# A change to a kernel

A Trainium2 kernel in Tile. Each change is traced through the code before it is run; then its result is given, and at the end why.

## The inputs

From the reference program:

~~~python
D_MODEL = 1024
BATCH = 1
SEQ = 512
DEPTH = 1
PLE_DIM = 256
EPS = 1e-6
NEG_INF = -1e30
N_Q_HEADS = 8
N_KV_HEADS = 2
HEAD_DIM = 64
Q_PER_KV = N_Q_HEADS // N_KV_HEADS
WINDOW = 128
BLOCK = 128
LRU_WIDTH = D_MODEL
LRU_BLOCKS = 8
LRU_BLOCK_DIM = LRU_WIDTH // LRU_BLOCKS
CONV_WIDTH = 4
LRU_C = 8.0
PEER_HEADS = 8
PEER_KEYS = 128
PEER_N_EXPERTS = PEER_KEYS * PEER_KEYS
PEER_QDIM = 256
PEER_HALF = PEER_QDIM // 2
PEER_TOPK = 16
PEER_CHUNK = 128
Q_W = N_Q_HEADS * HEAD_DIM
KV_W = N_KV_HEADS * HEAD_DIM
SPLIT_POINTS = (Q_W, Q_W + KV_W, Q_W + 2 * KV_W, Q_W + 2 * KV_W + LRU_WIDTH,
                Q_W + 2 * KV_W + 2 * LRU_WIDTH, Q_W + 2 * KV_W + 2 * LRU_WIDTH + D_MODEL)
IN_WIDTH = Q_W + 2 * KV_W + 2 * LRU_WIDTH + 2 * D_MODEL
kernel_name = "hybrid_swa_rglru_peer_block"
_drawn_inputs = setup_inputs
def setup_inputs(seed: int = 0) -> dict:
    key = jax.random.key(seed)
    ks = jax.random.split(key, 32)
    L, D = DEPTH, D_MODEL
    nrm = lambda k, shape, s: jax.random.normal(k, shape, jnp.float32) * s
    a0 = jax.random.uniform(ks[10], (L, LRU_WIDTH), jnp.float32, 0.9, 0.999)
    return {
        "x": nrm(ks[0], (BATCH, SEQ, D), 1.0),
        "p": nrm(ks[1], (L, BATCH, SEQ, PLE_DIM), 1.0),
        "norm_mix_g": 1.0 + nrm(ks[2], (L, D), 0.02),
        "w_in": nrm(ks[3], (L, D, IN_WIDTH), D ** -0.5),
        "attn_sink": nrm(ks[4], (L, N_Q_HEADS), 0.5),
        "conv_w": nrm(ks[5], (L, CONV_WIDTH, LRU_WIDTH), CONV_WIDTH ** -0.5),
        "conv_b": nrm(ks[6], (L, LRU_WIDTH), 0.02),
        "lru_wa": nrm(ks[7], (L, LRU_BLOCKS, LRU_BLOCK_DIM, LRU_BLOCK_DIM), LRU_BLOCK_DIM ** -0.5),
        "lru_ba": nrm(ks[8], (L, LRU_WIDTH), 0.02),
        "lru_wx": nrm(ks[9], (L, LRU_BLOCKS, LRU_BLOCK_DIM, LRU_BLOCK_DIM), LRU_BLOCK_DIM ** -0.5),
        "lru_bx": nrm(ks[11], (L, LRU_WIDTH), 0.02),
        "lru_lambda": jnp.log(a0) - jnp.log1p(-a0),
        "w_up_attn": nrm(ks[12], (L, Q_W, D), Q_W ** -0.5),
        "w_up_lru": nrm(ks[13], (L, LRU_WIDTH, D), LRU_WIDTH ** -0.5),
        "w_o": nrm(ks[14], (L, D, D), D ** -0.5),
        "norm_ffn_g": 1.0 + nrm(ks[15], (L, D), 0.02),
        "peer_wq": nrm(ks[16], (L, D, PEER_HEADS * PEER_QDIM), D ** -0.5),
        "peer_k1": nrm(ks[17], (L, PEER_KEYS, PEER_HALF), PEER_HALF ** -0.5),
        "peer_k2": nrm(ks[18], (L, PEER_KEYS, PEER_HALF), PEER_HALF ** -0.5),
        "peer_u": nrm(ks[19], (L, PEER_N_EXPERTS, D), D ** -0.5),
        "peer_v": nrm(ks[20], (L, PEER_N_EXPERTS, D), PEER_HEADS ** -0.5),
        "norm_ple_g": 1.0 + nrm(ks[21], (L, D), 0.02),
        "ple_w_gate": nrm(ks[22], (L, D, D), D ** -0.5),
        "ple_w_proj": nrm(ks[23], (L, PLE_DIM, D), PLE_DIM ** -0.5),
        "final_g": 1.0 + nrm(ks[24], (D,), 0.02),
    }
def setup_inputs(seed=0):
    import zlib
    import numpy as np
    out = dict(_drawn_inputs(seed))
    spreads = {}
    factors = {'norm_mix_g': 3.489,
     'attn_sink': 29.846,
     'lru_ba': 8.0,
     'lru_bx': 8.0,
     'norm_ple_g': 64.0,
     'final_g': 8.143,
     'conv_b': 3.363,
     'norm_ffn_g': 8.0}
    for name, (base, spread) in spreads.items():
        noise = np.random.default_rng([zlib.crc32(name.encode()), seed]).standard_normal(out[name].shape)
        drawn = base * np.exp(spread * noise) if base else spread * noise
        out[name] = __import__('jax').numpy.asarray(drawn.astype(out[name].dtype))
    for name, factor in factors.items():
        out[name] = (out[name] * factor).astype(out[name].dtype)
    return out
~~~

## The kernel

This version passes the check below. Parts that the changes do not touch are left out, as marked.

~~~python
import math
from contextlib import ExitStack
import concourse.bass as bass
import concourse.tile as tile
from concourse import mybir
# ... lines 6 to 11 stand in the diff
OP = mybir.AluOpType
AX = mybir.AxisListType
S, D = 512, 1024
NT = S // 128
KD = D // 128
EPS = 1e-6
NEG = -1e30
# ... lines 19 to 28 stand in the diff
IB = 4
@with_exitstack
def trunk_kernel(ctx: ExitStack, tc: tile.TileContext, x, xT, pT, small, sinkb, rows, w_in, w_ua, w_ul,
                 w_ab, w_o, w_q, k12, uT, vP, uN, w_pg, w_pp, out):
    nc = tc.nc
    G = ctx.enter_context(tc.tile_pool(name="glob", bufs=1))
    wsx = ExitStack()
    WS = wsx.enter_context(tc.tile_pool(name="wstream", bufs=2))
    DR = ctx.enter_context(tc.tile_pool(name="dram", bufs=1, space=bass.MemoryType.DRAM))
    PSUM = bass.MemoryType.PSUM
    ps_pool = [None]
    def bank(tag, bufs):
        return ps_pool[0].tile([128, 512], F32, name="b" + tag, tag=tag, bufs=bufs)
    def split(pool, src, n, tag, lo_eng=None, bufs=2):
        hi = pool.tile([128, n], F32R, name=tag + "h", tag=tag + "h", bufs=bufs)
        lo = pool.tile([128, n], F32R, name=tag + "l", tag=tag + "l", bufs=bufs)
        nc.scalar.activation(hi, src, AF.Copy)
        (lo_eng or nc.gpsimd).tensor_tensor(lo, src, hi.bitcast(F32), OP.subtract)
        return hi, lo
    def wload(src, lo_eng=None):
        raw = WS.tile([128, 1024], F32, name="wr", tag="wr", bufs=NWR)
        nc.sync.dma_start(raw, src)
        return split(WS, raw, 1024, "w", lo_eng)
    def mm3(ps, lh, ll, rh, rl, first, last):
        nc.tensor.matmul(ps, lh, rh, start=first, stop=False)
        nc.tensor.matmul(ps, lh, rl, start=False, stop=False)
        nc.tensor.matmul(ps, ll, rh, start=False, stop=last)
    sm = G.tile([128, 72], F32, name="sm")
    nc.scalar.dma_start(sm, small)
# ... lines 58 to 65 left out
    nc.vector.tensor_scalar(ident, iota, part, None, op0=OP.is_equal)
    def row_of(j):
        return bass.AP(tensor=rows.tensor, offset=rows.offset + j * D, ap=[[0, 128], [1, D]])
    def rstd_of(pool, srcs, tag, junks, parts=False):
# ... lines 70 to 73 left out
        if parts:
# ... lines 75 to 77 left out
            nc.vector.tensor_tensor(ssq, sq[0], sq[1], OP.add)
# ... lines 79 to 81 left out
        nc.vector.tensor_scalar(ms, ssq, 1.0 / D, EPS, op0=OP.mult, op1=OP.add)
        nc.vector.tensor_scalar(y, ms.bitcast(I32), 1, None, op0=OP.logical_shift_right)
        nc.vector.tensor_scalar(y, y, -1.0, float(0x5F3759DF), op0=OP.mult, op1=OP.add)
        yf = y.bitcast(F32)
        for c in (-3.0, -12.0, -768.0):
# ... lines 87 to 91 left out
            nc.vector.scalar_tensor_tensor(yf, t, c, yf, op0=OP.add, op1=OP.mult)
        nc.vector.tensor_scalar(o, yf, -1.0 / 8192, None, op0=OP.mult)
        return o
    def norm_tile(pool, src, row, xn, hi, lo, tag, pst):
        r = rstd_of(pool, [src], tag, [xn])
        nc.vector.scalar_tensor_tensor(xn, src, r, row, op0=OP.mult, op1=OP.mult)
        transposed(xn, hi, lo, pst)
    def transposed(xn, hi, lo, pst):
        for q in range(2):
            ps = bank(*pst)
# ... lines 102 to 104 left out
            o = slice(4 * q, 4 * q + 4)
            nc.scalar.activation(hi[:, o], pv, AF.Copy)
            nc.vector.tensor_tensor(lo[:, o], pv, hi[:, o].bitcast(F32), OP.subtract)
    wdram = DR.tile([128, TD // GRP, 128 * GRP], F32, name="wdram")
    hdram = DR.tile([NT, 128, D], F32, name="hdram")
    ppdram = DR.tile([NT, 128, D], F32, name="ppdram")
    gdram = DR.tile([KD, 2, 128, S], F32, name="gdram")
    pre = ExitStack()
    X = pre.enter_context(tc.tile_pool(name="xn", bufs=1))
    xh = X.tile([128, KD, S], F32R, name="xh")
    xl = X.tile([128, KD, S], F32R, name="xl")
    ath = X.tile([128, 4, S], F32R, name="ath")
    atl = X.tile([128, 4, S], F32R, name="atl")
    rech = X.tile([128, KD, S], F32R, name="rech")
    recl = X.tile([128, KD, S], F32R, name="recl")
    psa = pre.enter_context(tc.tile_pool(name="psa", bufs=1, space=PSUM))
    ps_pool[0] = psa
    PJ, AT, RI = ("pj", 3), ("at", 3), ("ri", 2)
    F_AT = {0: 6, 1: 3, 2: 3, 3: 3, 4: 1}
    plan = [("kqv", c) for c in range(6)]
    fill = [(c, j) for c in range(KD) for j in range(2)]
    for r in range(NT + 1):
        x0, x1, o0, o1 = 2 * r, 2 * r + 1, 2 * r - 2, 2 * r - 1
        n = F_AT[r]
        here = [("fill",) + fill.pop(0) for _ in range(n)]
# ... lines 130 to 166 left out
    def proj(ps):
        wh, wl = w_next()
# ... lines 169 to 171 left out
    with tc.tile_pool(name="xin", bufs=1) as XI:
# ... lines 173 to 196 left out
    with tc.tile_pool(name="att", bufs=1) as A, tc.tile_pool(name="lru", bufs=1) as L:
# ... lines 198 to 219 left out
        first = [bank(*PJ), bank(*PJ)]
# ... lines 221 to 235 left out
        ps = bank(*PJ)
# ... lines 237 to 239 left out
        ps = bank(*AT)
        for t in range(NT):
            ts = slice(t * 128, (t + 1) * 128)
# ... lines 243 to 269 left out
        def a_exp(n, i):
            _, kw, _, _ = kspan(n)
# ... lines 272 to 281 left out
        def a_pt(n, i):
            jp, g = divmod(i, 2)
            kb0, _, _, _ = kspan(n)
# ... lines 285 to 294 left out
        def a_out(n):
            kb0, _, tq, _ = kspan(n)
            pth, ptl = pts.pop(n)
            for g in range(2):
                po = bank(*AT)
# ... lines 300 to 340 left out
        def l_split(n):
            wr = L.tile([128, 256], F32, name="abr", tag="abr", bufs=2)
            nc.sync.dma_start(wr, w_ab[n])
            cs[n] = split(L, wr, 256, "ab", nc.vector) + split(L, xc[n], S, "c", nc.vector)
        def l_gates(n):
            wh, wl, ch, cl = cs.pop(n)
# ... lines 347 to 366 left out
        def l_scan(n):
# ... lines 368 to 370 left out
            nc.vector.tensor_tensor_scan(th, a, i, 0.0, OP.mult, OP.add)
        def l_gproj(n):
            pgs_[n] = bank(*PJ)
            proj(pgs_[n])
        def l_gelu(n):
            a, i, th = gt.pop(n)
            nc.scalar.activation(a, pgs_.pop(n), AF.Gelu_apprx_tanh)
            nc.vector.tensor_tensor(th, th, a, OP.mult)
            hsc[n] = th
        def l_rec(n):
            hs = hsc.pop(n)
            nc.scalar.activation(rech[:, n, :], hs, AF.Copy)
            nc.vector.tensor_tensor(recl[:, n, :], hs, rech[:, n, :].bitcast(F32), OP.subtract)
        def f_proj(c, j):
            ps = bank(*PJ)
            proj(ps)
            g = L.tile([128, S], F32, name="gf", tag="gf", bufs=2)
            nc.scalar.activation(g, ps, AF.Copy)
            nc.scalar.dma_start(gdram[c, j], g)
        run = {"l_proj": l_proj, "l_gproj": l_gproj, "fill": f_proj, "a_score": a_score, "a_exp": a_exp, "a_pt": a_pt,
               "a_out": a_out, "l_conv": l_conv, "l_split": l_split, "l_exp": l_exp, "l_scan": l_scan,
               "l_gelu": l_gelu, "l_rec": l_rec, "l_gates": l_gates}
        with tc.manual_schedule(engines={mybir.EngineType.Activation, mybir.EngineType.PE}):
            for op in plan[6:]:
                run[op[0]](*op[1:])
    R = ExitStack()
    M = R.enter_context(tc.tile_pool(name="mrg", bufs=1, side="right"))
    mh = M.tile([128, KD, S], F32R, name="mh")
    ml = M.tile([128, KD, S], F32R, name="ml")
# ... lines 400 to 402 left out
    with tc.tile_pool(name="mrgt", bufs=1) as MT:
        for c in range(KD):
            gt_ = MT.tile([128, 2, S], F32, name="gt", tag="gt", bufs=2)
            nc.sync.dma_start(gt_, gdram[c].rearrange("j p s -> p j s"))
            nc.scalar.activation(gt_, gt_, AF.Sigmoid)
            gs = [gt_[:, 0], gt_[:, 1]]
            raw = MT.tile([128, 512], F32, name="uar", tag="uar", bufs=2)
            nc.sync.dma_start(raw, w_ua[c])
            wh, wl = split(MT, raw, 512, "ua", nc.vector, bufs=1)
            pa = bank(*RI)
            for k in range(4):
                w = slice(k * 128, (k + 1) * 128)
                mm3(pa, wh[:, w], wl[:, w], ath[:, k, :], atl[:, k, :], k == 0, k == 3)
            wh, wl = w_next()
            pl = bank(*AT)
            for k in range(KD):
                w = slice(k * 128, (k + 1) * 128)
                mm3(pl, wh[:, w], wl[:, w], rech[:, k, :], recl[:, k, :], k == 0, k == KD - 1)
            nc.vector.tensor_tensor(gs[0], pa, gs[0], OP.mult)
            nc.vector.tensor_tensor(gs[1], pl, gs[1], OP.mult)
            nc.vector.tensor_tensor(gs[0], gs[0], gs[1], OP.add)
            nc.scalar.activation(mh[:, c, :], gs[0], AF.Copy)
            nc.vector.tensor_tensor(ml[:, c, :], gs[0], mh[:, c, :].bitcast(F32), OP.subtract)
    for t in range(NT):
        nc.scalar.dma_start(h_t[t], x[t * 128:(t + 1) * 128, :])
    pre.close()
    ctx_u = ExitStack()
    psu = ctx_u.enter_context(tc.tile_pool(name="psu", bufs=1, space=PSUM))
    psb = ExitStack()
    ps_pool[0] = psb.enter_context(tc.tile_pool(name="psb", bufs=1, space=PSUM))
    GB, HB = ("g", 4), ("h", 2)
    pos = [bank(*GB) for _ in range(NT)]
    for kp in range(4):
        wh, wl = wload(w_o[0, kp], nc.vector if kp % 2 else None)
        for kk in range(2):
            k = 2 * kp + kk
            w = slice(kk * 512, (kk + 1) * 512)
            for t in range(NT):
                ts = slice(t * 128, (t + 1) * 128)
                mm3(pos[t], mh[:, k, ts], ml[:, k, ts], wh[:, w], wl[:, w], k == 0, k == KD - 1)
    for t in range(NT):
        o = h_t[t][:, 0:512]
        nc.vector.tensor_tensor(o, pos[t], o, OP.add)
    for kp in range(4):
        raw = WS.tile([128, 1024], F32, name="wr", tag="wr", bufs=NWR)
        nc.sync.dma_start(raw, w_o[1, kp])
        rv = raw.rearrange("p (k c) -> p k c", k=2)
        o = slice(2 * kp, 2 * kp + 2)
        nc.scalar.activation(woh[:, o], rv, AF.Copy)
        nc.vector.tensor_tensor(wol[:, o], rv, woh[:, o].bitcast(F32), OP.subtract)
    DN = ExitStack()
    Q = DN.enter_context(tc.tile_pool(name="xn2", bufs=1))
    x2h = Q.tile([128, KD, S], F32R, name="x2h")
    x2l = Q.tile([128, KD, S], F32R, name="x2l")
    x2t = Q.tile([128, D], F32, name="x2t")
    with tc.tile_pool(name="nrm2", bufs=1) as T:
        row = T.tile([128, D], F32, name="row")
        nc.sync.dma_start(row, row_of(1))
        pr = T.tile([128, 2 * S], F32, name="pr")
        nc.scalar.dma_start(pr, pT)
        ph, pl = split(T, pr, 2 * S, "p", nc.vector, bufs=1)
        wpr = T.tile([128, 2 * D], F32, name="wpr")
        nc.scalar.dma_start(wpr, w_pp)
        wph, wpl = split(T, wpr, 2 * D, "wp", nc.vector, bufs=1)
        for t in range(NT):
            ts = slice(t * 128, (t + 1) * 128)
            ps = bank(*GB)
            for k in range(KD):
                mm3(ps, mh[:, k, ts], ml[:, k, ts], woh[:, k, :], wol[:, k, :], k == 0, k == KD - 1)
            o = h_t[t][:, 512:]
            nc.vector.tensor_tensor(o, ps, o, OP.add)
            nc.sync.dma_start(hdram[t], h_t[t])
            xn = x2t if t < NTG else T.tile([128, D], F32, name="hn", tag="hn", bufs=2)
            norm_tile(T, h_t[t], row, xn, x2h[:, :, ts], x2l[:, :, ts], "b", HB)
        for t in range(NT):
            for q in range(2):
                pp = bank(*GB)
                for k in range(2):
                    a = slice(k * S + t * 128, k * S + t * 128 + 128)
                    w = slice(k * D + q * 512, k * D + q * 512 + 512)
                    mm3(pp, ph[:, a], pl[:, a], wph[:, w], wpl[:, w], k == 0, k == 1)
                po = T.tile([128, 512], F32, name="po", tag="po", bufs=2)
                nc.scalar.activation(po, pp, AF.Copy)
                nc.sync.dma_start(ppdram[t, :, q * 512:(q + 1) * 512], po)
    R.close()
    actp = ctx.enter_context(tc.tile_pool(name="actp", bufs=1, side="right"))
    ug = actp.tile([128, 128], I32, name="ug")
    vg = actp.tile([128, 128], I32, name="vg")
# ... lines 491 to 498 stand in the diff
        for k in range(KD):
            c = slice(k * 128, (k + 1) * 128)
            mm3(ps, wh[:, c], wl[:, c], x2h[:, k, NTG * 128:], x2l[:, k, NTG * 128:], k == 0, k == KD - 1)
        u_gelu(e, ps)
    def u_gelu(e, ps):
        if AHEAD <= e < AHEAD + EXTRA:
            a = actx.tile([128, TD], F32, name="actx", tag="actx", bufs=EXTRA)
        else:
            a = actp.tile([128, TD], F32, name="act", tag="act", bufs=AHEAD)
        nc.scalar.activation(a, ps, AF.Gelu_apprx_tanh)
        acts[e] = a
    with tc.tile_pool(name="topk", bufs=1, side="right") as T:
        vals = T.tile([128, NT, 16, 16], F32, name="vals")
# ... lines 512 to 579 stand in the diff
                        c, w = L["cand"][:, h, :], L["cand2"][:, h, :]
                        nc.vector.max(top[t][:, h, 0:8], c)
                        nc.vector.max_index(posu[t][:, h, 0:8], top[t][:, h, 0:8], c)
                        nc.vector.match_replace(w, top[t][:, h, 0:8], c, -3.0e38)
# ... lines 584 to 641 stand in the diff
                    nc.vector.tensor_copy(vg, f)
                    return
# ... lines 644 to 656 stand in the diff
            t, q = NTG + n // 32, n % 32
            kind = PAT[n % len(PAT)]
            tr, trn = trs[t], trns[t]
            am = ams[n] = T2.tile([128, 4, 128], F32, name="am", tag="am" + kind, bufs=3 if kind == "P" else 2)
            for j, c in enumerate(range(4 * q, 4 * q + 4)):
                if kind == "A":
                    nc.scalar.activation(am[:, j, :], iota, AF.Abs, bias=trn[:, 0, c:c + 1])
                    nc.scalar.activation(am[:, j, :], am[:, j, :], AF.Relu, scale=trn[:, 1, c:c + 1],
                                         bias=tr[:, 2, c:c + 1])
                else:
                    (nc.vector if kind == "D" else nc.gpsimd).tensor_scalar(
                        am[:, j, :], iota, tr[:, 0, c:c + 1], tr[:, 2, c:c + 1], op0=OP.is_equal, op1=OP.mult)
        def b_make(n):
            t, q = NTG + n // 32, n % 32
            bm = bms[n] = T2.tile([128, 4, 128], F32, name="bm", tag="bm", bufs=4)
            nc.vector.tensor_tensor(bm, iota[:, None, :].to_broadcast([128, 4, 128]),
                                    trs[t][:, 1, 4 * q:4 * q + 4, None].to_broadcast([128, 4, 128]), OP.is_equal)
        def w_make(n):
            am, bm = ams.pop(n), bms.pop(n)
            pw = bank(*GB)
            for j in range(4):
                nc.tensor.matmul(pw[:, j * 128:(j + 1) * 128], am[:, j, :], bm[:, j, :], start=True, stop=True)
            tk = 4 * n
            if tk % GRP == 0:
                wst[0] = T2.tile([128, 128, GRP], F32, name="wst", tag="wst", bufs=2)
            o = tk % GRP
            nc.scalar.activation(wst[0][:, :, o:o + 4], pw.rearrange("p (t i) -> p i t", t=4), AF.Copy)
            if o + 4 == GRP:
                parts = [(0, IB), (IB, 128)] if n == NGRP - 1 else [(0, 128)]
# ... lines 686 to 724 stand in the diff
                for m in range(n, min(n + 7, NGRP)):
                    if m // 32 <= limit and m not in begun and m - n <= lead[PAT[m % len(PAT)]]:
                        begun.add(m)
                        a_make(m)
            nb = 0
            for n in range(NGRP):
                q, k = n % 32, n // 32
                have = k + (not later[k] and k + 1 < NTD)
                start(n, have)
# ... lines 734 to 743 stand in the diff
    psb.close()
    psy = ctx_u.enter_context(tc.tile_pool(name="psy", bufs=1, space=PSUM, reuse_waits="tile"))
    E = ctx.enter_context(tc.tile_pool(name="dense", bufs=1, side="right", reuse_waits="tile"))
    NG = 4
    def row_tile(name, tag, bufs):
        return E.tile([128, D], F32, name=name, tag=tag, bufs=bufs)
    vflat = vP.rearrange("a b d -> (a b) d")
    fetched = {}
    def g_fetch(j):
        src, idx, k = (uN, ug, j) if j < 128 else (vflat, vg, j - 128)
        b = row_tile("gb", "gb", NG)
        nc.gpsimd.indirect_dma_start(out=b, out_offset=None, in_=src,
                                     in_offset=bass.IndirectOffsetOnAxis(ap=idx[:, k:k + 1], axis=0))
        fetched[j] = b
    def g_use(j):
        b = fetched.pop(j)
        k = j % 128
        if j < 128:
            nc.vector.scalar_tensor_tensor(scr, b, 1.0, x2t, op0=OP.mult, op1=OP.mult, accum_out=dots[:, k:k + 1])
            if k == 127:
                nc.scalar.activation(cg, dots, AF.Gelu_apprx_tanh)
                nc.vector.tensor_tensor(cg, cg, gg, OP.mult)
        elif k == 0:
            nc.vector.tensor_scalar(yg, b, cg[:, 0:1], None, op0=OP.mult)
        else:
            nc.vector.scalar_tensor_tensor(yg, b, cg[:, k:k + 1], yg, op0=OP.mult, op1=OP.add)
    ys = [[psy.tile([128, 512], F32, name="y", tag="y", bufs=6) for _ in range(2)] for _ in range(NTD)]
    vs, vrs, hs, wts = {}, {}, {}, {}
    def wt_load(i):
        w = E.tile([128, TD // GRP, IB, GRP], F32, name="wt", tag="wt", bufs=2)
        nc.sync.dma_start(w.rearrange("p g i t -> p g (i t)"), wdram[:, :, i * IB * GRP:(i + 1) * IB * GRP])
        wts[i] = w
# ... lines 776 to 779 left out
    def v_split(e):
        vr = vrs.pop(e)
        vs[e] = split(E, vr, D, "v", nc.vector if e + AHEAD < 128 or e % 2 else nc.gpsimd)
    def h_make(e):
        a = acts.pop(e)
        hf = E.tile([128, TD], F32, name="hf", tag="hf", bufs=2)
        nc.vector.tensor_tensor(hf.rearrange("p (g t) -> p g t", t=GRP), a.rearrange("p (g t) -> p g t", t=GRP),
                                wts[e // IB][:, :, e % IB, :], OP.mult)
        hs[e] = split(E, hf, TD, "hx", nc.vector)
    def v_mm(e, t):
        (hh_, hl_), (vh, vl) = hs[e], vs[e]
        ts = slice(t * 128, (t + 1) * 128)
        for q in range(2):
            d = slice(q * 512, (q + 1) * 512)
            mm3(ys[t][q], hh_[:, ts], hl_[:, ts], vh[:, d], vl[:, d], e == 0, e == 127)
    def pw_load(c):
        raw = PW.tile([128, 1024], F32, name="wgr", tag="wgr", bufs=2)
        nc.sync.dma_start(raw, w_pg[c])
        nc.scalar.activation(wgh[:, c, :], raw, AF.Copy)
        nc.vector.tensor_tensor(wgl[:, c, :], raw, wgh[:, c, :].bitcast(F32), OP.subtract)
    def rate(e):
        return min(256, int(2.6 * (e + 1) - 1.4 * max(0, e + AHEAD - 127) - 1.3 * min(EXTRA, e + 1)))
    hs2, pjs, x3s, pgs = {}, {}, {}, {}
    def p_load(t):
        hs2[t] = row_tile("hh", "gb", NG)
        nc.sync.dma_start(hs2[t], hdram[t])
    def p_norm(t):
        h = hs2[t]
        if t < NTG:
            nc.vector.tensor_tensor(h, yg, h, OP.add)
        else:
            for q in range(2):
                d = slice(q * 512, (q + 1) * 512)
                nc.vector.tensor_tensor(h[:, d], ys[t - NTG][q], h[:, d], OP.add)
# ... lines 814 to 817 left out
    def p_trans(t):
        hn, hi, lo = x3s[t]
        transposed(hn, hi, lo, ("u", 2))
    def p_gate(t):
        _, hi, lo = x3s[t]
        pjs[t] = row_tile("pj", "vr", 4)
        nc.gpsimd.dma_start(pjs[t], ppdram[t])
        for q in range(2):
            d = slice(q * 512, (q + 1) * 512)
            pg = psy.tile([128, 512], F32, name="pg", tag="y", bufs=6)
            for k in range(KD):
                mm3(pg, hi[:, k, :], lo[:, k, :], wgh[:, k, d], wgl[:, k, d], k == 0, k == KD - 1)
            pgs[t, q] = pg
    def p_out(t):
        h = hs2[t]
        o = row_tile("o", "scr", 1)
        halves = [slice(q * 512, (q + 1) * 512) for q in range(2)]
        for q, d in enumerate(halves):
            sg = E.tile([128, 512], F32, name="sg2", tag="sg2", bufs=2)
            nc.scalar.activation(sg, pgs[t, q], AF.Sigmoid)
            nc.vector.tensor_tensor(sg, pjs[t][:, d], sg, OP.mult)
            nc.vector.tensor_tensor(h[:, d], h[:, d], sg, OP.add)
        r = rstd_of(E, [h[:, d] for d in halves], "d", [o[:, d] for d in halves], parts=True)
        for q, d in enumerate(halves):
            nc.vector.scalar_tensor_tensor(o[:, d], h[:, d], r, fgb[:, d], op0=OP.mult, op1=OP.mult)
            (nc.scalar if q else nc.sync).dma_start(out[t * 128:(t + 1) * 128, d], o[:, d])
    def v_tail():
        a, b, c = range(NTG, NT)
# ... lines 846 to 853 left out
        p_norm(b)
        p_trans(a)
        p_out(0)
        p_gate(a)
        p_norm(c)
        p_trans(b)
        p_out(a)
        p_gate(b)
        p_trans(c)
        p_out(b)
        p_gate(c)
        p_out(c)
# ... lines 866 to 875 stand in the diff
        cg = E.tile([128, 128], F32, name="cg")
        g0 = g1 = 0
        for e in range(128):
            if e % IB == 0 and e + IB < 128:
                wt_load(e // IB + 1)
            if e + 1 < 128:
                v_load(e + 2)
                v_split(e + 1)
                h_make(e + 1)
            if EXTRA <= e + 1 and e + AHEAD + 1 < 128:
                u_load(e + AHEAD + 1)
            if EXTRA <= e and e + AHEAD < 128:
                u_tile(e + AHEAD)
            if e + AHEAD == 127:
                DN.close()
                wsx.close()
                PW = ctx.enter_context(tc.tile_pool(name="plew", bufs=1))
                wgh = PW.tile([128, 8, 1024], F32R, name="wgh")
                wgl = PW.tile([128, 8, 1024], F32R, name="wgl")
                row = PW.tile([128, D], F32, name="row")
                fgb = PW.tile([128, D], F32, name="fgb")
            if e + AHEAD > 127 and (e + AHEAD) % 3 == 0 and (e + AHEAD - 128) // 3 < 8:
                pw_load((e + AHEAD - 128) // 3)
            for j in range(g0, rate(e)):
                g_fetch(j)
            for j in range(g1, g0):
                g_use(j)
            g1, g0 = g0, rate(e)
            if e == 119:
                nc.sync.dma_start(row, row_of(2))
                nc.sync.dma_start(fgb, row_of(3))
            if e == 120:
                for t in range(NT):
                    p_load(t)
            if e == 123:
                p_norm(0)
            if e < 126:
                for t in range(NTD):
                    v_mm(e, t)
        v_tail()
    ctx_u.close()
def _layout(inp):
# ... lines 918 to 920 left out
    def cols(v):
        return v.reshape(8, 128).T
# ... lines 923 to 927 left out
    o["xT"] = c(a["x"][0].T.reshape(KD, 128, S).transpose(1, 0, 2)).reshape(128, KD * S)
    o["pT"] = c(a["p"][0, 0].T.reshape(2, 128, S).transpose(1, 0, 2)).reshape(128, 2 * S)
    conv_w = a["conv_w"][0].T.reshape(8, 128, 4).transpose(1, 0, 2).reshape(128, 32)
    o["small"] = c(np.concatenate([cols(a[n][0]) for n in ("conv_b", "lru_ba", "lru_bx", "lru_lambda")] + [conv_w, cols(a["norm_mix_g"][0])],
# ... lines 932 to 942 left out
    o["w_q"] = ctiles(a["peer_wq"][0])
    o["k12"] = c(np.concatenate([a["peer_k1"][0].T, a["peer_k2"][0].T], axis=1))
    u = a["peer_u"][0]
    o["uT"] = c(u.reshape(128, 128, 8, 128).transpose(1, 3, 2, 0)).reshape(128, 128, 1024)
# ... lines 947 to 951 left out
def kernel(**inputs):
# ... lines 953 to 961 left out
    out = nc.dram_tensor("out_0_dram", (S, D), F32, kind="ExternalOutput").ap()
# ... lines 963 to 965 left out
    return r.results[0]["out_0_dram"].reshape(1, S, D)
~~~

## The check

Each version is built for the chip and then run in the instruction-level simulator with its race detector on. The run must end, and the outputs must be finite and agree with the reference within bounds. A version can fail by a data race, a semaphore race, a deadlock, NaN or inf, wrong values, a read of memory that it has not written, or a refusal by the build. The simulator fills memory that was never written with NaN and refuses most reads of bytes that still belong to an earlier tile. Tile gives a tile its slot at its first write; tiles of one tag take their slots in the order in which the code first writes them, while other ready work may be reordered; a deadlock over slots is found when the kernel is built.

## Change 1, to the kernel above

~~~diff
--- before.py
+++ after.py
@@ -6,6 +6,7 @@
 from concourse._compat import with_exitstack
 F32 = mybir.dt.float32
 F32R = mybir.dt.float32r
+BF16 = mybir.dt.bfloat16
 I32 = mybir.dt.int32
 U32 = mybir.dt.uint32
 AF = mybir.ActivationFunctionType
@@ -19,10 +20,10 @@
 NTG = 1
 NTD = NT - NTG
 TD = NTD * 128
-PAT = "DPPADPDP"
-EXTRA = 5
-AHEAD = 24
-F0, F1 = 5, 3
+PAT = "DPADPDAP"
+EXTRA = 3
+AHEAD = 20
+N4, F0 = 20, 4
 NCAND = 80
 NWR = 3
 GRP = 32
@@ -491,8 +492,15 @@
     gg = actp.tile([128, 128], F32, name="gg")
     actx = DN.enter_context(tc.tile_pool(name="actx", bufs=1))
     acts, us = {}, {}
+    uraw = {}
+    def u_raw(e):
+        uraw[e] = WS.tile([128, 1024], F32, name="wr", tag="wr", bufs=NWR)
+        nc.sync.dma_start(uraw[e], uT[e])
+    def u_split(e):
+        us[e] = split(WS, uraw.pop(e), 1024, "w", nc.vector)
     def u_load(e):
-        us[e] = wload(uT[e], nc.vector)
+        u_raw(e)
+        u_split(e)
     def u_tile(e):
         wh, wl = us.pop(e)
         ps = psu.tile([128, 512], F32, name="u", tag="u", bufs=2)[:, :TD]
@@ -512,68 +520,34 @@
         idxu = T.tile([128, NT, 16, 16], U32, name="idxu")
         x2f = T.tile([128, KD, TD], F32, name="x2f")
         order = list(range(NTG, NT)) + list(range(NTG))
-        tx = ExitStack()
-        T1 = tx.enter_context(tc.tile_pool(name="topk1", bufs=1, side="right"))
-        kr = T1.tile([128, 256], F32, name="kr")
-        nc.sync.dma_start(kr, k12)
-        k_h, k_l = split(T1, kr, 256, "k12", bufs=1)
-        for hh in range(16):
-            wh, wl = wload(w_q[hh])
-            ps = bank(*GB)
-            for k in range(KD):
-                c = slice(k * 128, (k + 1) * 128)
-                mm3(ps, wh[:, c], wl[:, c], x2h[:, k, :], x2l[:, k, :], k == 0, k == KD - 1)
-            qh2 = T1.tile([128, S], F32R, name="qh2", tag="qh2", bufs=2)
-            ql2 = T1.tile([128, S], F32R, name="ql2", tag="ql2", bufs=2)
-            nc.scalar.activation(qh2, ps, AF.Copy)
-            nc.vector.tensor_tensor(ql2, ps, qh2.bitcast(F32), OP.subtract)
-            pk = bank(*HB)
-            kk = slice((hh % 2) * 128, (hh % 2) * 128 + 128)
-            for t in order:
-                ts = slice(t * 128, (t + 1) * 128)
-                mm3(pk[:, ts], qh2[:, ts], ql2[:, ts], k_h[:, kk], k_l[:, kk], True, True)
-            sc = T1.tile([128, S], F32, name="sc", tag="sc", bufs=2)
-            nc.scalar.activation(sc, pk, AF.Copy)
-            for t in order:
-                s = sc[:, t * 128:(t + 1) * 128]
-                v, ix = vals[:, t, hh, :], idxu[:, t, hh, :]
-                w = T1.tile([128, 128], F32, name="mr", tag="mr", bufs=4)
-                nc.vector.max(v[:, 0:8], s)
-                nc.vector.max_index(ix[:, 0:8], v[:, 0:8], s)
-                nc.vector.match_replace(w, v[:, 0:8], s, -3.0e38)
-                nc.vector.max(v[:, 8:16], w)
-                nc.vector.max_index(ix[:, 8:16], v[:, 8:16], w)
-            if 4 <= hh < 4 + KD:
-                k = hh - 4
-                nc.vector.tensor_tensor(x2f[:, k], x2h[:, k, NTG * 128:].bitcast(F32),
-                                        x2l[:, k, NTG * 128:].bitcast(F32), OP.add)
-        tx.close()
-        tx = ExitStack()
-        T2 = tx.enter_context(tc.tile_pool(name="topk2", bufs=1, side="right", reuse_waits="tile"))
-        wst, top, posu, gs, trs, trns = {}, {}, {}, {}, {}, {}
+        top, posu, gs, trs, trns = {}, {}, {}, {}, {}
         def small(name, dt=F32):
-            return T2.tile([128, 128], dt, name=name, tag=name, bufs=1)
-        def topk2(t):
+            return T.tile([128, 128], dt, name=name, tag=name, bufs=1)
+        def topk2(t, cuts=((0, 8),)):
             steps = []
             do = steps.append
             L = {}
-            def begin():
-                L["idf"] = T2.tile([128, 16, 16], F32, name="idf", tag="idf", bufs=1)
-                nc.vector.tensor_copy(L["idf"], idxu[:, t])
-                L["ii"] = L["idf"].rearrange("p (h z) k -> p h z k", z=2)
-                vv = vals[:, t].rearrange("p (h z) k -> p h z k", z=2)
-                cand = L["cand"] = T2.tile([128, 8, NCAND], F32, name="cand", tag="cand", bufs=1)
-                L["cand2"] = T2.tile([128, 8, NCAND], F32, name="cand2", tag="cand2", bufs=1)
-                nc.vector.tensor_tensor(cand[:, :, 0:16], vv[:, :, 1, :], vv[:, :, 0, 0:1].to_broadcast([128, 8, 16]),
-                                        OP.add)
-                for a in range(1, 8):
-                    nc.vector.tensor_tensor(cand[:, :, 8 + 8 * a:16 + 8 * a], vv[:, :, 1, 0:8],
-                                            vv[:, :, 0, a:a + 1].to_broadcast([128, 8, 8]), OP.add)
-                nc.vector.tensor_tensor(cand[:, :, 72:80], vv[:, :, 0, 8:16],
-                                        vv[:, :, 1, 0:1].to_broadcast([128, 8, 8]), OP.add)
-                top[t] = T2.tile([128, 8, 16], F32, name="top", tag="top", bufs=1)
-                posu[t] = T2.tile([128, 8, 16], U32, name="posu", tag="posu", bufs=1)
-            do(begin)
+            def begin(lo, hi):
+                def run():
+                    if lo == 0:
+                        L["idf"] = T.tile([128, 16, 16], BF16, name="idf", tag="idf", bufs=1)
+                        L["ii"] = L["idf"].rearrange("p (h z) k -> p h z k", z=2)
+                        L["cand"] = T.tile([128, 8, NCAND], F32, name="cand", tag="cand", bufs=1)
+                        L["cand2"] = T.tile([128, 8, NCAND], F32, name="cand2", tag="cand2", bufs=1)
+                        top[t] = T.tile([128, 8, 16], F32, name="top", tag="top", bufs=1)
+                        posu[t] = T.tile([128, 8, 16], U32, name="posu", tag="posu", bufs=1)
+                    hs, n = slice(lo, hi), hi - lo
+                    nc.vector.tensor_copy(L["idf"][:, 2 * lo:2 * hi], idxu[:, t, 2 * lo:2 * hi])
+                    vv = vals[:, t].rearrange("p (h z) k -> p h z k", z=2)
+                    cand = L["cand"]
+                    nc.vector.tensor_tensor(cand[:, hs, 0:16], vv[:, hs, 1, :],
+                                            vv[:, hs, 0, 0:1].to_broadcast([128, n, 16]), OP.add)
+                    nc.vector.tensor_tensor(cand[:, hs, 16:72].rearrange("p h (a b) -> p h a b", b=8),
+                                            vv[:, hs, 1, None, 0:8].to_broadcast([128, n, 7, 8]),
+                                            vv[:, hs, 0, 1:8, None].to_broadcast([128, n, 7, 8]), OP.add)
+                    nc.vector.tensor_tensor(cand[:, hs, 72:80], vv[:, hs, 0, 8:16],
+                                            vv[:, hs, 1, 0:1].to_broadcast([128, n, 8]), OP.add)
+                return run
             def heads(h0):
                 def run():
                     for h in (h0, h0 + 1):
@@ -584,58 +558,54 @@
                         nc.vector.max(top[t][:, h, 8:16], w)
                         nc.vector.max_index(posu[t][:, h, 8:16], top[t][:, h, 8:16], w)
                 return run
-            for h0 in range(0, 8, 2):
-                do(heads(h0))
             def soft0():
-                g = gg if t < NTG else T2.tile([128, 128], F32, name="g", tag="g", bufs=2)
+                g = gg if t < NTG else T.tile([128, 128], F32, name="g", tag="g", bufs=2)
                 gs[t] = g
                 g3 = g.rearrange("p (h k) -> p h k", h=8)
                 nc.vector.tensor_tensor(g3, top[t], top[t][:, :, 0:1].to_broadcast([128, 8, 16]), OP.subtract)
                 nc.scalar.activation(g, g, AF.Exp)
-            do(soft0)
-            def place():
-                q8u = small("q8u", U32)
-                po = posu[t].rearrange("p h k -> p (h k)")
-                nc.vector.tensor_scalar(q8u, po, 3, None, op0=OP.logical_shift_right)
-                pf, q8, ov, aa, bb = small("pf"), small("q8"), small("ov"), small("aa"), small("bb")
-                nc.vector.tensor_copy(pf, po)
-                nc.vector.tensor_copy(q8, q8u)
-                nc.vector.tensor_scalar(ov, pf, 72.0, 0.0, op0=OP.subtract, op1=OP.max)
-                nc.vector.tensor_scalar(aa, q8, 1.0, 0.0, op0=OP.subtract, op1=OP.max)
-                nc.vector.tensor_tensor(aa, aa, ov, OP.add)
-                nc.vector.scalar_tensor_tensor(bb, q8, -8.0, pf, op0=OP.mult, op1=OP.add)
-                nc.vector.tensor_scalar(q8, q8, 1.0, 8.0, op0=OP.is_equal, op1=OP.mult)
-                nc.vector.tensor_tensor(bb, bb, q8, OP.add)
-                nc.vector.tensor_tensor(bb, bb, ov, OP.subtract)
-                L["ab"] = aa, bb
-            do(place)
+            def place(lo, hi):
+                def run():
+                    if lo == 0:
+                        L["w"] = small("q8u", U32), [small(n_) for n_ in ("pf", "q8", "ov", "aa", "bb")]
+                        L["ab"] = L["w"][1][3:]
+                    o = slice(16 * lo, 16 * hi)
+                    po = posu[t].rearrange("p h k -> p (h k)")[:, o]
+                    q8u, (pf, q8, ov, aa, bb) = L["w"][0][:, o], [x_[:, o] for x_ in L["w"][1]]
+                    nc.vector.tensor_scalar(q8u, po, 3, None, op0=OP.logical_shift_right)
+                    nc.vector.tensor_copy(pf, po)
+                    nc.vector.tensor_copy(q8, q8u)
+                    nc.vector.tensor_scalar(ov, pf, 72.0, 0.0, op0=OP.subtract, op1=OP.max)
+                    nc.vector.tensor_scalar(aa, q8, 1.0, 0.0, op0=OP.subtract, op1=OP.max)
+                    nc.vector.tensor_tensor(aa, aa, ov, OP.add)
+                    nc.vector.scalar_tensor_tensor(bb, q8, -8.0, pf, op0=OP.mult, op1=OP.add)
+                    nc.vector.tensor_scalar(q8, q8, 1.0, 8.0, op0=OP.is_equal, op1=OP.mult)
+                    nc.vector.tensor_tensor(bb, bb, q8, OP.add)
+                    nc.vector.tensor_tensor(bb, bb, ov, OP.subtract)
+                return run
             def soft1():
                 g = gs[t]
                 g3 = g.rearrange("p (h k) -> p h k", h=8)
-                sg = T2.tile([128, 8], F32, name="sgs", tag="sgs", bufs=2)
+                sg = T.tile([128, 8], F32, name="sgs", tag="sgs", bufs=2)
                 nc.vector.tensor_reduce(sg, g3, AX.X, OP.add)
                 nc.vector.reciprocal(sg, sg)
                 nc.vector.tensor_tensor(g3, g3, sg[:, :, None].to_broadcast([128, 8, 16]), OP.mult)
-            do(soft1)
             def pick(z, part):
                 def run():
                     if part == 0:
-                        L["i", z] = T2.tile([128, 128], F32, name=f"i{z}", tag=f"i{z}", bufs=1)
+                        L["i", z] = T.tile([128, 128], F32, name=f"i{z}", tag=f"i{z}", bufs=1)
                     hs = slice(4 * part, 4 * part + 4)
-                    eq = T2.tile([128, 4, 16, 16], F32, name="eq", tag="eq", bufs=1)
+                    eq = T.tile([128, 4, 16, 16], BF16, name="eq", tag="eq", bufs=1)
                     ab3 = L["ab"][z].rearrange("p (h k) -> p h k", h=8)[:, hs]
                     nc.vector.tensor_tensor(eq, iota[:, None, None, 0:16].to_broadcast([128, 4, 16, 16]),
                                             ab3[:, :, :, None].to_broadcast([128, 4, 16, 16]), OP.is_equal)
                     nc.vector.tensor_tensor(eq, eq, L["ii"][:, hs, z, None, :].to_broadcast([128, 4, 16, 16]), OP.mult)
                     nc.vector.tensor_reduce(L["i", z].rearrange("p (h k) -> p h k", h=8)[:, hs], eq, AX.X, OP.add)
                 return run
-            for z in range(2):
-                for part_ in range(2):
-                    do(pick(z, part_))
             def end():
                 i0, i1 = L["i", 0], L["i", 1]
                 if t < NTG:
-                    f = T2.tile([128, 128], F32, name="fi", tag="fi", bufs=1)
+                    f = T.tile([128, 128], F32, name="fi", tag="fi", bufs=1)
                     nc.vector.scalar_tensor_tensor(f, i0, 128.0, i1, op0=OP.mult, op1=OP.add)
                     nc.vector.tensor_copy(ug, f)
                     nc.vector.scalar_tensor_tensor(f, i1, 128.0, i0, op0=OP.mult, op1=OP.add)
@@ -644,13 +614,131 @@
                 ps = bank(*HB)
                 for j, src in enumerate((i0, i1, gs[t])):
                     nc.tensor.transpose(ps[:, j * 128:(j + 1) * 128], src, ident)
-                tr = trs[t] = T2.tile([128, 3, 128], F32, name="tr", tag="tr", bufs=2)
+                tr = trs[t] = T.tile([128, 3, 128], F32, name="tr", tag="tr", bufs=2)
                 pv = ps[:, 0:384].rearrange("p (j t) -> p j t", j=3)
                 nc.scalar.activation(tr, pv, AF.Copy)
-                trn = trns[t] = T2.tile([128, 2, 128], F32, name="trn", tag="trn", bufs=2)
+                trn = trns[t] = T.tile([128, 2, 128], F32, name="trn", tag="trn", bufs=2)
                 nc.scalar.activation(trn, pv[:, 0:3:2], AF.Copy, scale=-1.0)
+            for lo, hi in cuts:
+                do(begin(lo, hi))
+                for h0 in range(lo, hi, 2):
+                    do(heads(h0))
+                if hi == 8:
+                    do(soft0)
+                do(place(lo, hi))
+                for part_ in range(lo // 4, hi // 4):
+                    do(pick(0, part_))
+                    do(pick(1, part_))
+            do(soft1)
             do(end)
             return steps
+        NF = N4
+        raws, filled, loaded, fps = {}, [0], [0], {}
+        def f_load():
+            if loaded[0] < NF:
+                tag = ("wr", "wr", "wr", "wh", "wl")[loaded[0] % 5]
+                if tag == "wr":
+                    raw = WS.tile([128, 1024], F32, name=tag, tag=tag, bufs=NWR)
+                else:
+                    raw = WS.tile([128, 1024], F32R, name=tag, tag=tag, bufs=2).bitcast(F32)
+                raws[loaded[0]] = raw
+                nc.sync.dma_start(raw, uT[loaded[0]])
+                loaded[0] += 1
+        def fill(upto):
+            while filled[0] < min(upto, NF * KD):
+                e, k = divmod(filled[0], KD)
+                if k == 0:
+                    fps[0] = psu.tile([128, 512], F32, name="u", tag="u", bufs=2)[:, :TD]
+                nc.tensor.matmul(fps[0], raws[e][:, k * 128:(k + 1) * 128], x2f[:, k, :], start=k == 0,
+                                 stop=k == KD - 1)
+                if k == KD - 1:
+                    raws.pop(e)
+                    f_load()
+                    u_gelu(e, fps[0])
+                filled[0] += 1
+        tx = ExitStack()
+        T1 = tx.enter_context(tc.tile_pool(name="topk1", bufs=1, side="right"))
+        first = topk2(NTG, ((0, 4), (4, 8)))
+        with tc.manual_schedule():
+            kr = T1.tile([128, 256], F32, name="kr")
+            nc.sync.dma_start(kr, k12)
+            k_h, k_l = split(T1, kr, 256, "k12", lo_eng=nc.vector, bufs=1)
+            wraw, ws, qs, scs = {}, {}, {}, {}
+            def q_load(hh):
+                if hh < 16:
+                    wraw[hh] = WS.tile([128, 1024], F32, name="wr", tag="wr", bufs=NWR)
+                    nc.sync.dma_start(wraw[hh], w_q[hh])
+            def q_split(hh):
+                if hh < 16:
+                    ws[hh] = split(WS, wraw.pop(hh), 1024, "w")
+            def q_proj(hh):
+                wh, wl = ws.pop(hh)
+                ps = bank(*GB)
+                for k in range(KD):
+                    c = slice(k * 128, (k + 1) * 128)
+                    mm3(ps, wh[:, c], wl[:, c], x2h[:, k, :], x2l[:, k, :], k == 0, k == KD - 1)
+                qh2 = T1.tile([128, S], F32R, name="qh2", tag="qh2", bufs=2)
+                ql2 = T1.tile([128, S], F32R, name="ql2", tag="ql2", bufs=2)
+                nc.scalar.activation(qh2, ps, AF.Copy)
+                nc.vector.tensor_tensor(ql2, ps, qh2.bitcast(F32), OP.subtract)
+                qs[hh] = qh2, ql2
+            def q_keys(hh):
+                qh2, ql2 = qs.pop(hh)
+                pk = bank(*HB)
+                kk = slice((hh % 2) * 128, (hh % 2) * 128 + 128)
+                for t in order:
+                    ts = slice(t * 128, (t + 1) * 128)
+                    mm3(pk[:, ts], qh2[:, ts], ql2[:, ts], k_h[:, kk], k_l[:, kk], True, True)
+                scs[hh] = T.tile([128, S], F32, name="sc", tag="sc", bufs=4)
+                nc.scalar.activation(scs[hh], pk, AF.Copy)
+            def topk1(hh, t):
+                def run():
+                    s = scs[hh][:, t * 128:(t + 1) * 128]
+                    v, ix = vals[:, t, hh, :], idxu[:, t, hh, :]
+                    w = T.tile([128, 128], F32, name="mr", tag="mr", bufs=4)
+                    nc.vector.max(v[:, 0:8], s)
+                    nc.vector.max_index(ix[:, 0:8], v[:, 0:8], s)
+                    nc.vector.match_replace(w, v[:, 0:8], s, -3.0e38)
+                    nc.vector.max(v[:, 8:16], w)
+                    nc.vector.max_index(ix[:, 8:16], v[:, 8:16], w)
+                return run
+            rest = []
+            q_load(0)
+            q_load(1)
+            q_split(0)
+            for hh in range(16):
+                q_load(hh + 2)
+                q_split(hh + 1)
+                room = 6.4
+                if hh >= 2:
+                    topk1(hh - 2, NTG)()
+                    room -= 1.4
+                    rest += [(hh - 2, topk1(hh - 2, t)) for t in order[1:]]
+                if hh < KD:
+                    nc.vector.tensor_tensor(x2f[:, hh], x2h[:, hh, NTG * 128:].bitcast(F32),
+                                            x2l[:, hh, NTG * 128:].bitcast(F32), OP.add)
+                if hh >= 10 and len(first) > 9:
+                    first.pop(0)()
+                    room -= 2.5
+                while rest and (room > 0 or rest[0][0] <= hh - 5):
+                    rest.pop(0)[1]()
+                    room -= 1.4
+                q_proj(hh)
+                if hh:
+                    q_keys(hh - 1)
+            for _ in range(2):
+                f_load()
+            fill(4)
+            q_keys(15)
+            topk1(14, NTG)()
+            while len(first) > 9:
+                first.pop(0)()
+            topk1(15, NTG)()
+            rest += [(hh, topk1(hh, t)) for hh in (14, 15) for t in order[1:]]
+        tx.close()
+        tx = ExitStack()
+        T2 = tx.enter_context(tc.tile_pool(name="topk2", bufs=1, side="right", reuse_waits="tile"))
+        wst = {}
         NGRP = NTD * 32
         ams, bms = {}, {}
         def a_make(n):
@@ -686,39 +774,15 @@
                 for i0, i1 in parts:
                     nc.sync.dma_start(wdram[:, tk // GRP, i0 * GRP:i1 * GRP],
                                       wst[0][:, i0:i1].rearrange("p i t -> p (i t)"))
-        NF = AHEAD + EXTRA
-        raws, filled, loaded, fps = {}, [0], [0], {}
-        def f_load():
-            if loaded[0] < NF:
-                tag = ("wr", "wr", "wr", "wh", "wl")[loaded[0] % 5]
-                if tag == "wr":
-                    raw = WS.tile([128, 1024], F32, name=tag, tag=tag, bufs=NWR)
-                else:
-                    raw = WS.tile([128, 1024], F32R, name=tag, tag=tag, bufs=2).bitcast(F32)
-                raws[loaded[0]] = raw
-                nc.sync.dma_start(raw, uT[loaded[0]])
-                loaded[0] += 1
-        def fill(upto):
-            while filled[0] < min(upto, NF * KD):
-                e, k = divmod(filled[0], KD)
-                if k == 0:
-                    fps[0] = psu.tile([128, 512], F32, name="u", tag="u", bufs=2)[:, :TD]
-                nc.tensor.matmul(fps[0], raws[e][:, k * 128:(k + 1) * 128], x2f[:, k, :], start=k == 0,
-                                 stop=k == KD - 1)
-                if k == KD - 1:
-                    raws.pop(e)
-                    f_load()
-                    u_gelu(e, fps[0])
-                filled[0] += 1
         with tc.manual_schedule():
-            for _ in range(NWR + 2):
+            for _ in range(NWR):
                 f_load()
-            steps = topk2(NTG)
-            for step in steps[:-1]:
+            for k, step in enumerate(first):
+                fill((F0 * KD * (k + 1)) // len(first))
                 step()
-            fill(F0 * KD)
-            steps[-1]()
             later = [topk2(NTG + 1), topk2(NTG + 2), [s_ for t in range(NTG) for s_ in topk2(t)]]
+            later[0] = [f_ for _, f_ in rest] + later[0]
+            size = [len(x_) for x_ in later]
             lead = {"P": 6, "A": 3, "D": 2}
             begun = set()
             def start(n, limit):
@@ -734,10 +798,15 @@
                 while nb <= min(n + 2, NGRP - 1) and nb // 32 <= have:
                     b_make(nb)
                     nb += 1
-                if q % 2 == 0 and later[k] and (k < 2 or q >= 2):
+                while later[k] and len(later[k]) * 24 > size[k] * (23 - q):
                     later[k].pop(0)()
+                if n == NGRP - 12:
+                    u_raw(NF)
+                    u_raw(NF + 1)
+                if n == NGRP - 4:
+                    u_split(NF)
                 w_make(n)
-                fill(F0 * KD + (n + 1) * (NF - F0 - F1) * KD // NGRP)
+                fill(F0 * KD + (n + 1) * (NF - F0) * KD // NGRP)
             assert not any(later)
             fill(NF * KD)
         tx.close()
@@ -866,10 +935,16 @@
     ps_pool[0] = psu
     with tc.manual_schedule():
         v_load(0)
+        wt_load(0)
         v_load(1)
-        wt_load(0)
+        u_split(N4 + 1)
+        u_tile(N4)
         v_split(0)
+        u_raw(N4 + 2)
+        u_split(N4 + 2)
+        u_tile(N4 + 1)
         h_make(0)
+        u_tile(N4 + 2)
         scr = row_tile("scr", "scr", 1)
         yg = E.tile([128, D], F32, name="yg")
         dots = E.tile([128, 128], F32, name="dots")
~~~

### Trace

1. The hunks, in order.
 - Constants: `BF16` is added. `PAT` changes, `EXTRA` 5→3, `AHEAD` 24→20, and `N4, F0 = 20, 4` replaces `F0, F1`.
 - `u_load` is cut into `u_raw` (tag `wr`) and `u_split` (tags `wh`, `wl`).
 - The topk1 loop moves into `manual_schedule`, with `sc` (4 buffers) and `mr` now in pool T.
 - `topk2` takes `cuts`; its tiles move from T2 to T, `idf` and `eq` become BF16, and seven candidate adds become one.
 - `f_load` and `fill` move up, with `NF = N4`.
 - The group loop has a new pacing rule, and it prefetches experts 20 and 21.
 - The dense prologue runs `u_tile` for 20, 21 and 22.

2. Space. `act` and `actx` fall from 29 to 23 tiles of 1536 bytes, which frees 9216. T with T2 was 20480 + 77376 = 97856 bytes. T is now 20480 + 19520 + 10240 = 50240, and T2 is 55296, so the sum is 105536, which is 7680 more. The net is 1536 bytes less. PSUM stays at u 2, g 4, h 2 banks. Closed.

3. Can `sc` with four slots deadlock? `q_keys(hh-1)` in trip hh needs every reader of sc(hh-5) to be issued already.
 - `topk2(NTG, ((0,4),(4,8)))` has 6 + 7 + 2 = 15 steps, so six pops happen, at hh = 10..15.
 - For hh 2..9 room is 5.0, which allows four pops against three additions, so `rest` empties.
 - From hh = 10 room is 2.5, so two items go per trip. The remainders are: hh=10 {8}; 11 {9,9}; 12 {10,10,10}; 13 {10,11,11,11}; 14 {11,11,12,12,12}; 15 {12,12,12,13,13,13}.
 - `q_keys(15)` writes the slot of sc(11), whose readers are all issued. Had one item of 11 remained, `topk1(15, NTG)` would have blocked it on the Vector queue. None remains. Closed.

4. Weight slots in the same loop.
 - `q_load(hh+2)` needs wr(hh-1), released by a split issued at hh-2.
 - `q_split(hh+1)` needs wh(hh-1), released by `q_proj(hh-1)`.
 - `qh2(hh)` needs qh2(hh-2), released by the previous trip's `q_keys(hh-2)`.
 - `x2f` slices 0..7 are written at hh 0..7, before `fill(4)`. Closed.

5. Early steps of `topk2`. At hh=10, `begin(0,4)` reads vals and idxu rows 0..7, while `topk1(8, NTG)` is already issued. Steps for heads 4..7 come after `topk1(15, NTG)`. `place(0,4)` writes columns 0..63 and `pick(z,0)` reads only those. `soft0` runs after `heads(6)`. Closed.

6. Values and operand forms. Key indices reach 127, and bf16 holds them exactly. `eq` holds 0/1 times an index, and the reduce writes fp32 `L["i", z]`. The merged add puts vv1[b] + vv0[a] at 16 + 8(a-1) + b, which equals the old 8 + 8a + b. Each operand has three free dimensions, matching the three 3-D patterns in the Trainium skill's "DVE: scalar operands, raw-bit mode, write accounting and state across instructions". Closed.

7. Group loop.
 - `later` sizes are 12 + 13 = 25, 13 and 13. At q=23 the test is `len*24 > 0`, so each list is empty by then, and `have` rises at q=24. The `tr` of the next tile exists before groups 32 and 64.
 - In the pattern D P A D P D A P, a window of 3 holds at most 2 D, a window of 4 at most 1 A, and a window of 7 at most 3 P. The buffers are 2, 2 and 3. `bm` has at most 3 live of 4. Closed.

8. Fill and prefetch.
 - The target after group n is 32 + (n+1)*128//96. After n=83 it is 144, so experts 0..17 are done and all 20 loads issued. Experts 18 and 19 sit in wh and wl.
 - `u_raw(20)` and `u_raw(21)` at n=84 find free wr slots. `u_split(20)` at n=92 finds a free wh and a free wl. Closed.

9. Dense prologue. `u_split(21)` takes the slots of 18 and 19, and `u_split(22)` follows `u_tile(20)`. Experts 20..22 go to `actx` with 3 buffers. In the loop, `u_load(23)` comes at e=2 and `u_tile(23)` at e=3, so none is skipped. The last are `u_load(127)` at e=106 and `u_tile(127)` at e=107, before `DN.close()`. Closed.

10. Gather rate. `rate` gives 1, 2, 3, 6, 9, 11. At e=4 six rows are outstanding for four `gb` slots. Pool waits for `g_use(3)` on the Vector queue, and nothing ahead of that use needs the later fetches. At e=99 it is int(260 - 3.9) = 256, so all 256 rows are fetched and used before e=108. Closed.

11. What else depends on `AHEAD`? The unchanged loop has `if e + AHEAD > 127 and (e + AHEAD) % 3 == 0 and (e + AHEAD - 128) // 3 < 8:` followed by `pw_load((e + AHEAD - 128) // 3)`. Does it still load all eight chunks?
 - With AHEAD=24, sums 129, 132, ..., 150 fall at e = 105, 108, ..., 126 and give c = 0..7.
 - With AHEAD=20, sum 129 falls at e=109 (c=0), 132 at 112 (1), 135 at 115 (2), 138 at 118 (3), 141 at 121 (4), 144 at 124 (5), 147 at 127 (6).
 - Sum 150, c = 22//3 = 7, would need e=130. `for e in range(128)` stops at 127.
 - So `pw_load(7)` is never called from the loop. The writers of `wgh[:, c, :]` and `wgl[:, c, :]` that are printed are only those in `pw_load`.

12. Who reads chunk 7? In `p_gate`, `for k in range(KD): mm3(pg, hi[:, k, :], lo[:, k, :], wgh[:, k, d], wgl[:, k, d], ...)` runs k to 7 for every token tile. `p_gate(a)`, `p_gate(b)` and `p_gate(c)` are printed in `v_tail`. Lines 846 to 853 of `v_tail` are left out. They are unchanged, and the old loop already loaded chunk 7, so nothing printed points to a load there. `PW` is opened after `DN.close()` and `wsx.close()`, in space those pools may have held, so chunk 7 holds either an earlier tile's bytes or unwritten ones.

13. Weighing. The schedules, slots and values of the rewritten top-k closed. The one fault found is the constant `AHEAD` reaching the `pw_load` pacing: chunk 7 of `wgh` and `wgl` is not written, and the first matmul of `p_gate` with k=7 reads it. This does not depend on timing. The forecast is a refused read of bytes that the tile never wrote, ahead of any NaN in the output.

Verdict before the run: it reads memory that it has not written, or goes out of bounds (chance of passing: 4 in 100).

### Result

The version read memory that it had not written, or went out of bounds.

~~~text
RuntimeError: Attempt to read data for sbuf tensor wgh_14794 (id: 2361) accessed memory that's potentially conflicting with
  - x2h_3035 (line 456, id: 450)
~~~

## Trying a fix

Steps 11 and 12 found it: with `AHEAD = 20` the every-third pacing ends at chunk 6, so `pw_load(7)` never runs. `p_gate` reads chunk 7 of `wgh`, named in the message as `wgh_14794`, whose bytes still belong to `x2h_3035`. All eight loads must fit after e = 107.

~~~diff
--- before.py
+++ after.py
@@ -970,6 +970,6 @@
                 row = PW.tile([128, D], F32, name="row")
                 fgb = PW.tile([128, D], F32, name="fgb")
-            if e + AHEAD > 127 and (e + AHEAD) % 3 == 0 and (e + AHEAD - 128) // 3 < 8:
-                pw_load((e + AHEAD - 128) // 3)
+            if e + AHEAD > 127 and (e + AHEAD) % 2 == 0 and (e + AHEAD - 128) // 2 < 8:
+                pw_load((e + AHEAD - 128) // 2)
             for j in range(g0, rate(e)):
                 g_fetch(j)
~~~

Sums 128, 130, ..., 142 fall at e = 108, 110, ..., 122 and load chunks 0 to 7 once each, after `PW` opens at e = 107 and before `v_tail`. Space is unchanged. The two `wgr` slots turn over faster, but each reuse waits only for Scalar and Vector work issued four trips earlier, and the readers of `x2h` are issued before the first load. A race elsewhere that the refused read hid is the remaining risk. Chance of passing: 91 in 100.

The patched version passed the check.

The run confirms that eight loads in the loop close the refused read; the patched version was not run on a chip. The patch cures the fault and gives up only the three-trip spacing of the `pw_load` calls, nothing of the change. "All eight loads must fit after e = 107" is too strict: the condition asks that of loads paced by it, but a load between the loop and the first `p_gate` would also precede its readers.

## Why change 1 failed

The rule that decides the case comes from the kernel's code: each chunk that `p_gate` reads has to be loaded before it. Before the change, `AHEAD = 24` protected these lines, because the eighth paced load came at e = 126, the last trip but one of the loop.

On a chip the missing load would do harm as well, by the code's own logic: bytes left from earlier use would serve as gate weights and give wrong outputs. That was not run.

The trace in hindsight. Step 11 decided it by following `AHEAD` into unchanged code and counting the trips; step 12 supplied the reader. The 7680-byte growth, the 15 steps of `first`, the 25, 13 and 13 entries of `later`, the target 144 after group 83 and the rates 1, 2, 3, 6, 9, 11 recompute. Step 7 is wrong in one detail: `have` rises at q=24 only for the first tile, with its list of 25. A list of 13 is already empty at q=22, since 1*24 > 13*1, so for the second tile `have` rises at q=23. That is earlier than the step says and does not alter its closing.

Step 12 rested partly on the omitted part of `v_tail`, where it inferred that no load of chunk 7 stands. The result bears that out, and it settles which of the step's two possibilities held: earlier bytes lay there. The patched version keeps the rewritten top-k, so its pass supports the slot and order closings in steps 3 to 10 for the build and the simulator only.

To carry over. When a change alters a lookahead constant, find every unchanged condition that uses it and list the trips at which each paced load fires. Check that every chunk read later is loaded before its first read, either at a trip that the loop reaches or after the loop.
